# Differential-attention layer: queue of deferred sub-layer-norm steps, and how it is drained between the last head and the output projection

A Trainium2 kernel in Tile, reviewed for correctness before it was run.

## The reference

~~~python
import math
import jax
import jax.numpy as jnp
from jax import lax
import numpy as np
D_MODEL = 1024
BATCH = 1
SEQ = 1024
DEPTH = 2
N_EVEN = (DEPTH + 1) // 2
N_ODD = DEPTH // 2
Q_BLOCK = 128
RMS_EPS = 1e-6
NEG_INF = -1e30
FOX_HEADS = 8
FOX_HEAD_DIM = 64
FOX_WIDTH = FOX_HEADS * FOX_HEAD_DIM
FORGET_BIAS_MEAN = 3.0
MLA_HEADS = 8
MLA_NOPE_DIM = 64
MLA_ROPE_DIM = 32
MLA_V_DIM = 64
MLA_Q_RANK = 384
MLA_KV_RANK = 256
ROPE_THETA = 10000.0
EVEN_IN_WIDTH = 3 * FOX_WIDTH + FOX_HEADS + MLA_Q_RANK + MLA_KV_RANK + MLA_ROPE_DIM
EVEN_MIX_WIDTH = FOX_WIDTH + MLA_HEADS * MLA_V_DIM
DIFF_HEADS = 8
DIFF_HEAD_DIM = 64
DIFF_V_DIM = 2 * DIFF_HEAD_DIM
ODD_IN_WIDTH = 4 * DIFF_HEADS * DIFF_HEAD_DIM + DIFF_HEADS * DIFF_V_DIM
ODD_MIX_WIDTH = DIFF_HEADS * DIFF_V_DIM
D_FF = 2816
CONV_WIDTH = 3
kernel_name = 'hybrid_fox_mla_diffattn_convffn_trunk'
def _rms_norm(x, g):
    xf = x.astype(jnp.float32)
    y = xf * lax.rsqrt(jnp.mean(xf * xf, axis=-1, keepdims=True) + RMS_EPS)
    return (y * g.astype(jnp.float32)).astype(x.dtype)
def _rope_tables(seq, dim, dtype):
    inv = ROPE_THETA ** (-jnp.arange(0, dim, 2, dtype=jnp.float32) / dim)
    ang = jnp.arange(seq, dtype=jnp.float32)[:, None] * inv[None, :]
    return jnp.cos(ang).astype(dtype), jnp.sin(ang).astype(dtype)
def _apply_rope(x, cos, sin):
    x1, x2 = jnp.split(x, 2, axis=-1)
    return jnp.concatenate([x1 * cos - x2 * sin, x1 * sin + x2 * cos], axis=-1)
def _alibi_slopes(n):
    return 2.0 ** (-8.0 * jnp.arange(1, n + 1, dtype=jnp.float32) / n)
def _causal_mask(s0, seq):
    qpos = s0 + jnp.arange(Q_BLOCK)
    kpos = jnp.arange(seq)
    return qpos[:, None] >= kpos[None, :], (qpos[:, None] - kpos[None, :]).astype(jnp.float32)
def _merge_blocks(o):
    o = jnp.moveaxis(o, 0, 1)
    return o.reshape(o.shape[0], -1, o.shape[3] * o.shape[4])
def _fox_attention(q, k, v, log_f):
    seq, dh = q.shape[1], q.shape[3]
    c = jnp.cumsum(log_f, axis=1).transpose(0, 2, 1)
    scale = dh ** -0.5
    def block(i):
        s0 = i * Q_BLOCK
        qb = lax.dynamic_slice_in_dim(q, s0, Q_BLOCK, axis=1)
        cq = lax.dynamic_slice_in_dim(c, s0, Q_BLOCK, axis=2)
        mask, _ = _causal_mask(s0, seq)
        logits = jnp.einsum('bqhd,bkhd->bhqk', qb, k).astype(jnp.float32) * scale
        logits = logits + cq[..., :, None] - c[..., None, :]
        logits = jnp.where(mask, logits, NEG_INF)
        p = jax.nn.softmax(logits, axis=-1).astype(v.dtype)
        return jnp.einsum('bhqk,bkhd->bqhd', p, v)
    return _merge_blocks(lax.map(block, jnp.arange(seq // Q_BLOCK)))
def _mla_attention(q_nope, q_rope, k_nope, k_rope, v):
    seq = q_nope.shape[1]
    scale = (MLA_NOPE_DIM + MLA_ROPE_DIM) ** -0.5
    def block(i):
        s0 = i * Q_BLOCK
        qn = lax.dynamic_slice_in_dim(q_nope, s0, Q_BLOCK, axis=1)
        qr = lax.dynamic_slice_in_dim(q_rope, s0, Q_BLOCK, axis=1)
        mask, _ = _causal_mask(s0, seq)
        logits = (jnp.einsum('bqhd,bkhd->bhqk', qn, k_nope)
                  + jnp.einsum('bqhr,bkr->bhqk', qr, k_rope)).astype(jnp.float32) * scale
        logits = jnp.where(mask, logits, NEG_INF)
        p = jax.nn.softmax(logits, axis=-1).astype(v.dtype)
        return jnp.einsum('bhqk,bkhd->bqhd', p, v)
    return _merge_blocks(lax.map(block, jnp.arange(seq // Q_BLOCK)))
def _diff_attention(q1, q2, k1, k2, v, lam, slopes):
    seq, dh = q1.shape[1], q1.shape[3]
    scale = dh ** -0.5
    def block(i):
        s0 = i * Q_BLOCK
        q1b = lax.dynamic_slice_in_dim(q1, s0, Q_BLOCK, axis=1)
        q2b = lax.dynamic_slice_in_dim(q2, s0, Q_BLOCK, axis=1)
        mask, dist = _causal_mask(s0, seq)
        alibi = -slopes[:, None, None] * dist[None]
        l1 = jnp.einsum('bqhd,bkhd->bhqk', q1b, k1).astype(jnp.float32) * scale + alibi
        l2 = jnp.einsum('bqhd,bkhd->bhqk', q2b, k2).astype(jnp.float32) * scale + alibi
        p = (jax.nn.softmax(jnp.where(mask, l1, NEG_INF), axis=-1)
             - lam * jax.nn.softmax(jnp.where(mask, l2, NEG_INF), axis=-1)).astype(v.dtype)
        return jnp.einsum('bhqk,bkhd->bqhd', p, v)
    return _merge_blocks(lax.map(block, jnp.arange(seq // Q_BLOCK)))
def _even_mixer(h, w_in, b_forget, q_norm, w_uq, kv_norm, w_ukv, w_out, cos, sin):
    bsz, seq, _ = h.shape
    proj = h @ w_in
    cuts = np.cumsum([FOX_WIDTH, FOX_WIDTH, FOX_WIDTH, FOX_HEADS, MLA_Q_RANK, MLA_KV_RANK]).tolist()
    fq, fk, fv, fg, c_q, c_kv, k_r = jnp.split(proj, cuts, axis=-1)
    shp = (bsz, seq, FOX_HEADS, FOX_HEAD_DIM)
    log_f = jax.nn.log_sigmoid((fg + b_forget).astype(jnp.float32))
    fox_out = _fox_attention(fq.reshape(shp), fk.reshape(shp), fv.reshape(shp), log_f)
    q = (_rms_norm(c_q, q_norm) @ w_uq).reshape(bsz, seq, MLA_HEADS, MLA_NOPE_DIM + MLA_ROPE_DIM)
    q_nope, q_rope = jnp.split(q, [MLA_NOPE_DIM], axis=-1)
    q_rope = _apply_rope(q_rope, cos[:, None, :], sin[:, None, :])
    kv = (_rms_norm(c_kv, kv_norm) @ w_ukv).reshape(bsz, seq, MLA_HEADS, MLA_NOPE_DIM + MLA_V_DIM)
    k_nope, v = jnp.split(kv, [MLA_NOPE_DIM], axis=-1)
    k_rope = _apply_rope(k_r, cos, sin)
    mla_out = _mla_attention(q_nope, q_rope, k_nope, k_rope, v)
    return jnp.concatenate([fox_out, mla_out], axis=-1) @ w_out
def _odd_mixer(h, w_in, lq1, lk1, lq2, lk2, subln, w_out, slopes, lambda_init):
    bsz, seq, _ = h.shape
    qk_w = DIFF_HEADS * 2 * DIFF_HEAD_DIM
    q, k, v = jnp.split(h @ w_in, [qk_w, 2 * qk_w], axis=-1)
    q = q.reshape(bsz, seq, DIFF_HEADS, 2, DIFF_HEAD_DIM)
    k = k.reshape(bsz, seq, DIFF_HEADS, 2, DIFF_HEAD_DIM)
    v = v.reshape(bsz, seq, DIFF_HEADS, DIFF_V_DIM)
    f32 = jnp.float32
    lam = (jnp.exp(jnp.sum(lq1.astype(f32) * lk1.astype(f32)))
           - jnp.exp(jnp.sum(lq2.astype(f32) * lk2.astype(f32))) + lambda_init)
    o = _diff_attention(q[..., 0, :], q[..., 1, :], k[..., 0, :], k[..., 1, :], v, lam, slopes)
    o = o.reshape(bsz, seq, DIFF_HEADS, DIFF_V_DIM)
    o = _rms_norm(o, subln) * (1.0 - lambda_init)
    return o.reshape(bsz, seq, ODD_MIX_WIDTH) @ w_out
def _causal_dwconv(a, w, b):
    seq = a.shape[1]
    ap = jnp.pad(a, ((0, 0), (CONV_WIDTH - 1, 0), (0, 0)))
    out = b
    for tap in range(CONV_WIDTH):
        out = out + ap[:, tap:tap + seq] * w[tap]
    return out
def _conv_ffn(h, w_up, conv_w, conv_b, w_down):
    gate, val = jnp.split(h @ w_up, [D_FF], axis=-1)
    act = jax.nn.gelu(_causal_dwconv(gate, conv_w, conv_b), approximate=True)
    return (act * val) @ w_down
def setup_inputs(seed: int = 0) -> dict:
    key = jax.random.key(seed)
    ks = jax.random.split(key, 23)
    f32 = jnp.float32
    def nrm(k, shape, scale):
        return jax.random.normal(k, shape, f32) * scale
    def gain(k, shape):
        return 1.0 + nrm(k, shape, 0.1)
    return {
        'x': nrm(ks[0], (BATCH, SEQ, D_MODEL), 1.0),
        'norm_mix_pre': gain(ks[1], (DEPTH, D_MODEL)),
        'norm_mix_post': gain(ks[2], (DEPTH, D_MODEL)),
        'norm_ffn_pre': gain(ks[3], (DEPTH, D_MODEL)),
        'norm_ffn_post': gain(ks[4], (DEPTH, D_MODEL)),
        'even_w_in': nrm(ks[5], (N_EVEN, D_MODEL, EVEN_IN_WIDTH), D_MODEL ** -0.5),
        'even_b_forget': FORGET_BIAS_MEAN + nrm(ks[6], (N_EVEN, FOX_HEADS), 0.5),
        'even_q_norm': gain(ks[7], (N_EVEN, MLA_Q_RANK)),
        'even_w_uq': nrm(ks[8], (N_EVEN, MLA_Q_RANK, MLA_HEADS * (MLA_NOPE_DIM + MLA_ROPE_DIM)), MLA_Q_RANK ** -0.5),
        'even_kv_norm': gain(ks[9], (N_EVEN, MLA_KV_RANK)),
        'even_w_ukv': nrm(ks[10], (N_EVEN, MLA_KV_RANK, MLA_HEADS * (MLA_NOPE_DIM + MLA_V_DIM)), MLA_KV_RANK ** -0.5),
        'even_w_out': nrm(ks[11], (N_EVEN, EVEN_MIX_WIDTH, D_MODEL), EVEN_MIX_WIDTH ** -0.5),
        'odd_w_in': nrm(ks[12], (N_ODD, D_MODEL, ODD_IN_WIDTH), D_MODEL ** -0.5),
        'odd_lambda_q1': nrm(ks[13], (N_ODD, DIFF_HEAD_DIM), 0.1),
        'odd_lambda_k1': nrm(ks[14], (N_ODD, DIFF_HEAD_DIM), 0.1),
        'odd_lambda_q2': nrm(ks[15], (N_ODD, DIFF_HEAD_DIM), 0.1),
        'odd_lambda_k2': nrm(ks[16], (N_ODD, DIFF_HEAD_DIM), 0.1),
        'odd_subln': gain(ks[17], (N_ODD, DIFF_V_DIM)),
        'odd_w_out': nrm(ks[18], (N_ODD, ODD_MIX_WIDTH, D_MODEL), ODD_MIX_WIDTH ** -0.5),
        'ffn_w_up': nrm(ks[19], (DEPTH, D_MODEL, 2 * D_FF), D_MODEL ** -0.5),
        'ffn_conv_w': nrm(ks[20], (DEPTH, CONV_WIDTH, D_FF), CONV_WIDTH ** -0.5),
        'ffn_conv_b': nrm(ks[21], (DEPTH, D_FF), 0.02),
        'ffn_w_down': nrm(ks[22], (DEPTH, D_FF, D_MODEL), D_FF ** -0.5),
    }
def reference(x, norm_mix_pre, norm_mix_post, norm_ffn_pre, norm_ffn_post,
              even_w_in, even_b_forget, even_q_norm, even_w_uq, even_kv_norm, even_w_ukv, even_w_out,
              odd_w_in, odd_lambda_q1, odd_lambda_k1, odd_lambda_q2, odd_lambda_k2, odd_subln, odd_w_out,
              ffn_w_up, ffn_conv_w, ffn_conv_b, ffn_w_down):
    cos, sin = _rope_tables(x.shape[1], MLA_ROPE_DIM, x.dtype)
    slopes = _alibi_slopes(DIFF_HEADS)
    for layer in range(DEPTH):
        i = layer // 2
        h = _rms_norm(x, norm_mix_pre[layer])
        if layer % 2 == 0:
            m = _even_mixer(h, even_w_in[i], even_b_forget[i], even_q_norm[i], even_w_uq[i],
                            even_kv_norm[i], even_w_ukv[i], even_w_out[i], cos, sin)
        else:
            lambda_init = 0.8 - 0.6 * math.exp(-0.3 * layer)
            m = _odd_mixer(h, odd_w_in[i], odd_lambda_q1[i], odd_lambda_k1[i], odd_lambda_q2[i],
                           odd_lambda_k2[i], odd_subln[i], odd_w_out[i], slopes, lambda_init)
        x = x + _rms_norm(m, norm_mix_post[layer])
        h = _rms_norm(x, norm_ffn_pre[layer])
        f = _conv_ffn(h, ffn_w_up[layer], ffn_conv_w[layer], ffn_conv_b[layer], ffn_w_down[layer])
        x = x + _rms_norm(f, norm_ffn_post[layer])
    return x
_drawn_inputs = setup_inputs
def setup_inputs(seed=0):
    import zlib
    import numpy as np
    out = dict(_drawn_inputs(seed))
    spreads = {}
    factors = {'odd_lambda_k1': 2.951, 'ffn_conv_b': 3.415, 'odd_lambda_k2': 3.269}
    for name, (base, spread) in spreads.items():
        noise = np.random.default_rng([zlib.crc32(name.encode()), seed]).standard_normal(out[name].shape)
        drawn = base * np.exp(spread * noise) if base else spread * noise
        out[name] = jnp.asarray(drawn.astype(out[name].dtype))
    for name, factor in factors.items():
        out[name] = (out[name] * factor).astype(out[name].dtype)
    return out
~~~

## The kernel before

This version produced NaN or inf:

~~~text
NonfiniteError: oT1_101 has 16384 nan elements, 25%
~~~

Parts that the change does not touch are left out, as marked.

~~~python
import math
from contextlib import ExitStack
from itertools import chain
import concourse.bass as bass
import concourse.tile as tile
from concourse import mybir
from concourse.masks import make_identity
from concourse._compat import with_exitstack
F32 = mybir.dt.float32
F32R = mybir.dt.float32r
I32 = mybir.dt.int32
BF16 = mybir.dt.bfloat16
AF = mybir.ActivationFunctionType
ALU = mybir.AluOpType
PSUM = bass.MemoryType.PSUM
DRAM = bass.MemoryType.DRAM
P = 128
S = 1024
D = 1024
KT = 8
FF = 2816
NF = 22
NP = 11
TAIL = 5
FOX_DENSE = (21, 21, 16, 16, 21, 21, 5, 13)
DIFF_DENSE = (29, 31, 28, 32, 30, 30, 28, 25)
GRAIN = 1
LAG = 8
NA = 2
PP = 1
WU = 16
VB = ("mm", "mm", "S", "S") * 2
LV = 1
AH = (1, 1)
VT = "Q"
SB = 4
P2T = "mm"
MLA_DENSE = (8, 8, 6, 6, 6, 7, 18, 18)
HALF = 512
EPS = 1e-6
BIG = 3.0e38
LAMBDA_INIT = 0.8 - 0.6 * math.exp(-0.3)
MLA_SCALE = 96.0 ** -0.5
C_CW = 0
C_CB = 132
C_SUB = 176
C_QN = 177
C_KVN = 180
C_BF = 182
NCOL = 183
# ... lines 51 to 53 left out
def trunk(ctx: ExitStack, tc: tile.TileContext, a: dict):
    nc = tc.nc
    sb = ctx.enter_context(tc.tile_pool(name="sb", bufs=1))
    ps = ctx.enter_context(tc.tile_pool(name="ps", bufs=1, space=PSUM))
    dr = ctx.enter_context(tc.tile_pool(name="dr", bufs=1, space=DRAM))
    BUFS = dict(X=14, Q=18, T=6, raw=2, WL=8)
    SHAPE = dict(X=[P, 4, HALF], Q=[P, HALF], T=[P, 1024], raw=[P, 1024], WL=[P, HALF])
# ... lines 61 to 64 left out
    def buf(tag, name):
        return sb.tile(SHAPE[tag], F32, tag=tag, name=nm(name), bufs=BUFS[tag])
    PB = dict(S=2, mm=2, tr=3, pv=1)
    def bank(tag, n=HALF):
        return ps.tile([P, n], F32, tag=tag, name=nm("ps" + tag), bufs=PB[tag])
    def small(n, tag, bufs=SB):
        return sb.tile([P, n], F32, tag=tag, name=nm(tag), bufs=bufs)
    def ostage(name, n=256, bufs=1):
        return sb.tile([P, n], F32, tag="os" + name, name=nm("os" + name), bufs=bufs)
    ident = sb.tile([P, P], F32, tag="ident", name="ident")
    make_identity(nc, ident)
    ones = sb.tile([P, P], F32, tag="ones", name="ones")
    nc.vector.memset(ones, 1.0)
    epsc = sb.tile([P, 1], F32, tag="eps", name="eps")
    nc.vector.memset(epsc, EPS)
    cols = sb.tile([P, NCOL], F32, tag="cols", name="cols")
    maskd = sb.tile([P, P], F32, tag="maskd", name="maskd")
    warm = sb.tile([P, 1], F32, tag="warm", name="warm")
# ... lines 83 to 86 left out
    xd = [a["x"]] + [dr.tile([S, D], F32, tag=f"xd{i}", name=f"xd{i}") for i in range(3)] + [a["out"]]
    cn_d = dr.tile([5, P, S], F32, tag="cn_d", name="cn_d")
    kr_d = dr.tile([2, 32, S], F32, tag="kr_d", name="kr_d")
    cr_d = dr.tile([2, S], F32, tag="cr_d", name="cr_d")
    ck_d = dr.tile([8, S], F32, tag="ck_d", name="ck_d")
    oT_d = [dr.tile([2, 8, P, S], F32, tag=f"oT{i}", name=f"oT{i}") for i in range(2)]
    u_d = [{n: dr.tile([NP, P, HALF], F32, tag=f"u{n}{i}", name=f"u{n}{i}") for n in ("A11", "A12", "A22", "S1", "S2", "S3", "S4")}
# ... lines 94 to 109 left out
    def mm3(out, prods, first, last):
        n = len(prods)
        for j, (l, r) in enumerate(prods):
# ... lines 113 to 115 left out
            if pace["after"] is not None:
                tc.add_manual_dep(ins, pace["after"].name, behind, reason="pace")
# ... lines 118 to 253 left out
    def scores(prods, i, t, bias, scale=-1.0, diag=None):
        W = (i + 1) * P
# ... lines 256 to 278 left out
    PTQ = {i: sb.tile([P, HALF], F32, tag=f"pt{i}", name=f"pt{i}") for i in range(2)}
# ... lines 280 to 444 left out
    def ffn_up(layer, H):
        prepped = {}
        def prep(f):
# ... lines 448 to 452 left out
            A = {}
# ... lines 454 to 477 left out
        def run_a(f):
            A = prepped[f]
            return prod("S", A["S4"], H["B22"]), prod("tr", A["S3"], H["T3"])
        def run_b(f, p3, p7):
            A = prepped.pop(f)
# ... lines 483 to 539 left out
        for i, f in enumerate(order):
            for g in order[:NA] if i == 0 else order[max(i, NA):i + 1]:
                if g not in pa:
                    pa[g] = run_a(g)
            y[f] = run_b(f, *pa.pop(f))
            if i % 2:
                spill(f - NP, y.pop(f - NP), y.pop(f))
            if i + 2 < NF:
                prep(order[i + 2])
    def ffn_down(layer, fin_e, fin_a, fin_b):
# ... lines 550 to 574 left out
        def prod(an, bn, tags, between=(), tail=0):
# ... lines 576 to 582 left out
            for g0 in range(0, NP, 2):
# ... lines 584 to 600 left out
                if between:
                    between.pop(0)()
            for mt in range(4):
                for g, t in held:
# ... lines 605 to 736 left out
    def fox_head(h, r):
# ... lines 738 to 740 left out
        for j in (3, 2, 1, 0):
            pts = []
            for i in (2 * j, 2 * j + 1):
                W = (i + 1) * P
# ... lines 745 to 795 left out
    def mla_v(g):
        wvm = wload(a["ukv_v"][g], 512)
        if True:
            for half in range(2):
                V = buf("X", "Vm")
# ... lines 801 to 848 left out
    def mla_head(h, r):
        K = 96 if h % 2 == 0 else 128
        done = 0.0
        for j in (3, 2, 1, 0):
            pts = []
            for i in (2 * j, 2 * j + 1):
                W = (i + 1) * P
                t = buf("T", "t")
                qs = slice((i % 4) * P, (i % 4 + 1) * P)
                mn = scores(lambda half, w: hl(tuple(x[:K, qs] for x in r["q"][i // 4]), tuple(x[:K, :w] for x in r["k"][half])),
                            i, t, tmask[:, (7 - i) * P:], -MLA_SCALE)
                li = softmax_exp(t, W, mn)
                nc.gpsimd.tensor_scalar(t[:, :W], t[:, :W], li, 1.0, ALU.mult, ALU.mult)
                pts.append(t)
                done += W / 9216
                yield done
            done = yield from pv64(pts, 2 * j, vblk(vm, h), h % 2, oT_d[0], 4 + h // 2, done)
    part = {}
    dense = chain(named("v1", mla_v(1)), *(named(f"m{p}", mla_qk(p)) for p in range(1, 4)),
                  out_first(a["e_out"], oT_d[0], part))
    ready.add("m0")
    for h in range(8):
        until(dense, f"m{h // 2}", *(["v1"] if h == 4 else []))
        weave(mla_head(h, mqk[h // 2][h % 2]), dense, MLA_DENSE[h])
    def mixer_end(layer, w_src, oT, part, rest=None):
        B, xqs, sse = {}, {}, {}
        gq = buf("X", "gains").rearrange("p (j a) c -> p j (a c)", j=2)
        gpost = gain_bc(a["g_mix_post"][layer], gq[:, 0, :])
        gpre = gain_bc(a["g_ffn_pre"][layer], gq[:, 1, :])
        def fin_0(m):
            xqs[m] = xq_pair("T")
            x_load(m, 2 * layer, xqs[m])
        def fin_e(m, n, src):
            sse[m] = post_early(n, src, gpost, xqs[m][1][:, :HALF])
        def fin_a(m, n, late, early):
            post_late(m, n, late, sse[m], early, gpost, 2 * layer, xqs[m], PP)
            pre_norm_a(xqs[m], gpre)
        def fin_b(m):
            pre_norm_b(xqs.pop(m), ffn_in_evac(B, m))
        up = ffn_up(layer, B)
        out_second(w_src, oT, part, fin_0, fin_e, fin_a, fin_b, lambda n: next(up), rest)
        ffn_in_sums(B)
        run(up)
    def ffn_end(layer, last):
        hT = {}
        gq = buf("X", "gains").rearrange("p (j a) c -> p j (a c)", j=2)
        gpost = gain_bc(a["g_ffn_post"][layer], gq[:, 0, :])
        gpre = None if last else gain_bc(a["g_mix_pre"][layer + 1], gq[:, 1, :])
        xqs, sse = {}, {}
        def fin_e(m, n, src):
            sse[m] = post_early(n, src, gpost, ostage("o", bufs=2).bitcast(BF16))
        def fin_a(m, n, late, early):
            xqs[m] = xq_pair("X")
            x_load(m, 2 * layer + 1, xqs[m])
            post_late(m, n, late, sse[m], early, gpost, 2 * layer + 1, xqs[m], last, last)
            if not last:
                pre_norm_a(xqs[m], gpre)
        def fin_b(m):
            if not last:
                pre_norm_b(xqs.pop(m), hT_evac(hT, m))
        ffn_down(layer, fin_e, fin_a, fin_b)
        return hT
    run(dense)
    mixer_end(0, a["e_out"], oT_d[0], part)
    hT = ffn_end(0, False)
    lv = buf("T", "lv")
    nc.sync.dma_start(lv[:, 0:256], a["lamv"].partition_broadcast(P))
    ls = sb.tile([P, 4], F32, tag="ls", name="ls")
    for j in range(2):
        nc.vector.tensor_tensor(lv[:, 256 + 64 * j:320 + 64 * j], lv[:, 128 * j:128 * j + 64], lv[:, 128 * j + 64:128 * j + 128], ALU.mult)
        nc.vector.tensor_reduce(ls[:, j:j + 1], lv[:, 256 + 64 * j:320 + 64 * j], mybir.AxisListType.X, ALU.add)
    nc.scalar.activation(ls[:, 0:2], ls[:, 0:2], AF.Exp)
    nc.vector.tensor_tensor(ls[:, 2:3], ls[:, 1:2], ls[:, 0:1], ALU.subtract)
    nc.vector.tensor_scalar(ls[:, 2:3], ls[:, 2:3], -LAMBDA_INIT, None, ALU.add)
    nlam = ls[:, 2:3]
    nc.vector.tensor_scalar(ls[:, 3:4], cols[:, C_SUB:C_SUB + 1], 1.0 - LAMBDA_INIT, None, ALU.mult)
    subg = ls[:, 3:4]
    def diff_v(gr, tag="WL"):
        wv = []
        for kp in range(2):
            wv += wload(a["oin_v"][gr, kp], 1024, tag)
        V = dv[gr]
        for half in (0, 1):
            v = V[half] = buf("X", "vd")
            for mp in range(2):
                o = bank("mm")
                for mi in range(2):
                    ms = slice((2 * mp + mi) * P, (2 * mp + mi + 1) * P)
                    for k in range(KT):
                        wk = tuple(t[:, (k % 2) * 256:(k % 2 + 1) * 256] for t in wv[k // 2])
                        mm3(o[:, mi * 256:(mi + 1) * 256], hl(hk(hT, half, k, ms), wk), k == 0, k == KT - 1)
                        if k % (2 * GRAIN) == 2 * GRAIN - 1 and (mi == 0 or k < KT - 1):
                            yield
                ov = o.rearrange("p (m c) -> p m c", m=2)
                hi, lo = v[:, 2 * mp:2 * mp + 2, 0:256], v[:, 2 * mp:2 * mp + 2, 256:512]
                nc.scalar.copy(R(hi), ov)
                nc.vector.tensor_tensor(R(lo), ov, hi, ALU.subtract)
                if mp:
                    ready.add((gr, half))
                yield
    dv = [{} for _ in range(4)]
    dqk = [[] for _ in range(8)]
    diff_qk = lambda h: qk_pair(dqk[h], a["oin_T"][h], a["oin_T"][8 + h], hT, 0.125 * 2.0 ** (h + 1),
                               *([] if h else [(("q", 0), ("k", 0), ("q", 1), ("k", 1))]))
    def sub_a(h, halves, l):
        n = len(halves)
        sc = bank(SUBB, 4 * n)
        for i, half in enumerate(halves):
            for c in range(2):
                sq = ostage("hl"[c])
                nc.scalar.activation(sq, osub[:, half, c * 256:(c + 1) * 256], AF.Square)
                for m in range(2):
                    b = 4 * i + 2 * c + m
                    nc.tensor.matmul(sc[:, b:b + 1], sq[:, m * P:(m + 1) * P], ones[:, 0:1], start=True, stop=True)
        r, rhl = small(8, "r8", 2)[:, :4 * n], small(16, "rhl", 2)
        rh, rl = rhl[:, :4 * n], rhl[:, 8:8 + 4 * n]
        l = l[:, 4 * halves[0]:4 * halves[0] + 4 * n]
        nc.vector.scalar_tensor_tensor(l, l, EPS, l, ALU.mult, ALU.mult)
        rstd_newton(sc, 1.0 / P, r, l)
        nc.vector.tensor_copy(R(rh), r)
        nc.vector.tensor_tensor(rl, r, rh, ALU.subtract)
        return [lambda i=i, half=half: sub_b(h, half, osub[:, half, :], rh[:, 4 * i:4 * i + 4], rl[:, 4 * i:4 * i + 4])
                for i, half in enumerate(halves)]
    def sub_b(h, half, o, rh, rl):
        eng = nc.vector if h == 7 and LV else nc.gpsimd
        for c in range(2):
            dh, dl = ostage("h"), ostage("l")
            for m in range(2):
                ms, mc = slice(m * P, (m + 1) * P), slice(2 * c + m, 2 * c + m + 1)
                eng.tensor_scalar(R(dh[:, ms]), ident, rh[:, mc], 1.0, ALU.mult, ALU.mult)
                eng.tensor_scalar(R(dl[:, ms]), ident, rl[:, mc], 1.0, ALU.mult, ALU.mult)
            rb = bank(SUBB, 256)
            nc.tensor.matmul(rb, ones_r, R(dh), start=True, stop=False)
            nc.tensor.matmul(rb, ones_r, R(dl), start=False, stop=True)
            oc = o[:, c * 256:(c + 1) * 256]
            nc.vector.scalar_tensor_tensor(oc, oc, subg, rb, ALU.mult, ALU.mult)
            oh, ol = ostage("o", bufs=2), ostage("o", bufs=2)
            split(oc, oh, ol, eng)
            qs = slice(half * HALF + c * 256, half * HALF + (c + 1) * 256)
            nc.sync.dma_start(oT_d[1][0, h, :, qs], oh)
            nc.sync.dma_start(oT_d[1][1, h, :, qs], ol)
    def diff_head(h, maps, V, pend):
        hc = (h % 2) * P
        done, l1s = 0.0, small(8, "l1", 2)
        for j in (3, 2, 1, 0):
            i0 = 2 * j
            pts = []
            for i in (i0, i0 + 1):
                W = (i + 1) * P
                lc = l1s[:, i:i + 1]
                es = []
                for r in maps:
                    t = buf("T", "t")
                    mn = scores(lambda half, w: qk2(r, i, half, w), i, t, dist[:, (7 - i) * P:], -(2.0 ** -(h + 1)))
                    rs = softmax_exp(t, W, mn, None if es else lc)
                    es.append(t)
                    done += W / 18432
                    if len(es) < 2:
                        yield done
                f = small(1, "f")
                nc.vector.tensor_scalar(f, rs, lc, nlam, ALU.mult, ALU.mult)
                nc.vector.scalar_tensor_tensor(es[0][:, :W], es[1][:, :W], f, es[0][:, :W], ALU.mult, ALU.add)
                pts.append(es[0])
                yield done
            if pend:
                pend[:0] = pend.pop(0)() or []
            ov = bank("pv", 256)
            nb = i0 + 2
            for kb in range(0, nb, 2):
                if j == 3 and kb == 4 and pend:
                    pend.pop(0)()
                for (b, hi, lo, c0) in p_transpose(pts, i0, kb):
                    v = V[b // 4][:, b % 4, :]
                    mm3(ov[:, c0:256], hl((v[:, hc:hc + P], v[:, 256 + hc:256 + hc + P]), (hi, lo)), b == 0, b == nb - 1)
                    done += (256 - c0) / 9216
                if kb + 2 < nb:
                    yield done
            o = osub[:, j // 2, :]
            nc.scalar.copy(o[:, (j % 2) * 256:(j % 2 + 1) * 256], ov)
            if h == 7 and j % 2 == 0:
                pend.append(lambda half=j // 2: sub_a(h, [half], l1s))
            elif j == 0:
                pend.append(lambda: sub_a(h, [0, 1], l1s))
            yield done
    values, maps = diff_v(0, VT), diff_qk(0)
    while (0, 0) not in ready:
        next(values)
    while not dqk[0] or 0 not in dqk[0][0]["k"]:
        next(maps)
    run(values)
    run(maps)
    PTQ["t"] = buf("X", "ptq")
    misc = buf("X", "distq")
    dist = misc[:, 0:2, :].rearrange("p a c -> p (a c)")
    osub = misc[:, 2:4, :]
    nc.sync.dma_start(dist, a["dist"])
    pend = []
    SUBB = "tr"
    part = {}
    dense = chain(*(named(f"d{n}", diff_qk(n)) if n < 8 else named(f"v{n - 8}", diff_v(n - 8)) for n in (1, 9, 2, 3, 10, 4, 5, 11, 6, 7)),
                  out_first(a["o_out"], oT_d[1], part))
    ready.update(("d0", "v0"))
    for h in range(8):
        until(dense, f"d{h}", f"v{h // 2}")
        weave(diff_head(h, dqk[h], dv[h // 2], pend), dense, DIFF_DENSE[h])
    pend.pop(0)()
    def rest():
        while pend:
            pend[:0] = pend.pop(0)() or []
    run(dense)
    mixer_end(1, a["o_out"], oT_d[1], part, rest)
    ffn_end(1, True)
def _layout(inp):
    import numpy as np
    f = np.float32
    c = np.ascontiguousarray
    def tiles(w, n, width=128):
        k = w.shape[0] // 128
        return c(w.reshape(k, 128, n, width).transpose(2, 1, 0, 3))
    def rows(w, per):
        k = w.shape[0] // 128
        return c(w.reshape(k // per, per, 128, w.shape[1]).transpose(0, 2, 1, 3))
    o = {}
    o["x"] = c(inp["x"].reshape(S, D))
    for name, src in (("g_mix_pre", "norm_mix_pre"), ("g_mix_post", "norm_mix_post"),
                      ("g_ffn_pre", "norm_ffn_pre"), ("g_ffn_post", "norm_ffn_post")):
        o[name] = c(inp[src])
    w = inp["even_w_in"][0]
    o["ein_T"] = tiles(np.concatenate([w[:, :1024], w[:, 1544:2184]], 1), 13).reshape(13, 128, 1024)
    kr = w[:, 2184:2216]
    misc = np.concatenate([kr, kr[:, 16:], kr[:, :16], w[:, 1536:1544]], 1)
    o["ein_misc"] = c(misc.reshape(8, 128, 72).transpose(1, 0, 2)).reshape(128, 576)
    o["ein_v"] = rows(w[:, 1024:1536], 2).reshape(4, 128, 1024)
    uq = inp["even_w_uq"][0].reshape(384, 8, 96)
    uq = np.concatenate([uq[:, :, :64].reshape(384, 512), uq[:, :, 64:80].reshape(384, 128), uq[:, :, 80:].reshape(384, 128)], 1)
    o["uq"] = tiles(uq, 6).reshape(6, 128, 384)
    ukv = inp["even_w_ukv"][0].reshape(256, 8, 128)
    o["ukv_k"] = tiles(c(ukv[:, :, :64]).reshape(256, 512), 4).reshape(4, 128, 256)
    o["ukv_v"] = tiles(c(ukv[:, :, 64:]).reshape(256, 512), 2, 256).reshape(2, 128, 512)
    o["e_out"] = c(inp["even_w_out"][0]).reshape(8, 128, 1024)
    o["o_out"] = c(inp["odd_w_out"][0]).reshape(8, 128, 1024)
    w = inp["odd_w_in"][0]
    o["oin_T"] = tiles(w[:, :2048], 16).reshape(16, 128, 1024)
    v = w[:, 2048:].reshape(2, 4, 128, 4, 256)
    o["oin_v"] = c(v.transpose(3, 0, 2, 1, 4)).reshape(4, 2, 128, 1024)
    up = inp["ffn_w_up"].reshape(2, 8, 128, 2, NF, 128)
    o["ffn_up"] = c(up.transpose(0, 4, 3, 2, 1, 5)).reshape(2, NF, 2, 128, 1024)
    o["ffn_down"] = c(inp["ffn_w_down"].reshape(2, NF, 128, 1024))
    cols = np.zeros((128, NCOL), f)
    cols[:, C_CW:C_CW + 132] = inp["ffn_conv_w"].reshape(2, 3, NF, 128).transpose(3, 0, 1, 2).reshape(128, 132)
    cols[:, C_CB:C_CB + 44] = inp["ffn_conv_b"].reshape(2, NF, 128).transpose(2, 0, 1).reshape(128, 44)
    cols[:, C_SUB] = inp["odd_subln"][0]
    cols[:, C_QN:C_QN + 3] = inp["even_q_norm"][0].reshape(3, 128).T
    cols[:, C_KVN:C_KVN + 2] = inp["even_kv_norm"][0].reshape(2, 128).T
    cols[:8, C_BF] = inp["even_b_forget"][0]
    o["cols"] = cols
    o["lamv"] = c(np.concatenate([inp["odd_lambda_q1"][0], inp["odd_lambda_k1"][0], inp["odd_lambda_q2"][0], inp["odd_lambda_k2"][0]]))
    inv = (f(10000.0) ** (-np.arange(0, 32, 2, dtype=f) / f(32))).astype(f)
    ang = (np.arange(S, dtype=f)[:, None] * inv[None, :]).astype(f)
    cos, sin = np.cos(ang).astype(f).T, np.sin(ang).astype(f).T
    o["rope_q"] = c(np.stack([np.tile(cos, (8, 1)), np.tile(sin, (8, 1))]))
    o["rope_k"] = c(np.concatenate([cos, cos, -sin, sin]))
    p_, j_ = np.arange(128)[:, None], np.arange(1024)[None, :]
    dist = (p_ + 896 - j_).astype(f)
    o["tmask"] = np.where(dist >= 0, f(0), f(-1e30)).astype(f)
    o["maskd"] = c(o["tmask"][:, 896:])
    o["dist"] = np.where(dist >= 0, -dist, f(-1e30)).astype(f)
    return o
def kernel(**inputs):
    import numpy as _np
    import concourse.bacc as _bacc
    import concourse.tile as _tile
    from concourse import mybir as _mybir
    from concourse.bass_utils import run_bass_kernel_spmd as _run
    lay = _layout({k: _np.asarray(v) for k, v in inputs.items()})
    nc = _bacc.Bacc("TRN2", target_bir_lowering=False, num_devices=1)
    arrays, args = {}, {}
    for name, arr in lay.items():
        arrays[f"in_{name}_dram"] = arr
        args[name] = nc.dram_tensor(f"in_{name}_dram", arr.shape, _mybir.dt.from_np(arr.dtype), kind="ExternalInput").ap()
    args["out"] = nc.dram_tensor("out_0_dram", (S, D), _mybir.dt.float32, kind="ExternalOutput").ap()
    with _tile.TileContext(nc, schedule_with_timeline_sim=True, auto_bufs=True) as tc:
        trunk(tc, args)
    r = _run(nc, [arrays], core_ids=[0])
    return r.results[0]["out_0_dram"].reshape(1, S, D)
~~~

## The change

The sub-layer norm of each differential-attention head is deferred through the list `pend`, so that it overlaps the next head's scores and P·V work. `sub_a` computes the reciprocal RMS and returns the `sub_b` steps that scale, split and store each half of the head's output. The change removes the separate call after the head loop. Whatever head 7 leaves in the queue is now drained, with the steps it returns, by `rest()` inside the output projection.

~~~diff
--- before.py
+++ after.py
@@ -1050,9 +1050,8 @@
     ready.update(("d0", "v0"))
     for h in range(8):
         until(dense, f"d{h}", f"v{h // 2}")
         weave(diff_head(h, dqk[h], dv[h // 2], pend), dense, DIFF_DENSE[h])
-    pend.pop(0)()
     def rest():
         while pend:
             pend[:0] = pend.pop(0)() or []
     run(dense)
~~~

## The check

The check is the build for the chip, then a run in the instruction-level simulator with its race detector on. The run must end, and the outputs must be finite and agree with the reference within bounds. The ways it can end:

A. it passes
B. a data race: two accesses to the same memory (SBUF, PSUM or DRAM) that nothing orders, a PSUM bank conflict among them
C. a semaphore race: a wait that different increments can meet, or an increment or clear that is not ordered with a wait and can change what the wait sees
D. deadlock or hang: instructions wait on each other for ever, whether the build finds the cycle, the simulator stops, or the run times out
E. NaN or inf turns up in an output or on the way
F. wrong values: finite, but they differ from the reference by more than the check allows
G. a read of memory that was never written or still holds another tile's data, or an access out of bounds
H. the build refuses the kernel: no space, an operand or instruction that the hardware rules do not allow, or a check of the builder such as low-precision accumulation
I. the chip stops the program with an error

## The review, before the run

**What the edit repairs.** During head 7 the queue goes as follows.
- At j=2 it receives `sub_a(7,[1])`. At j=1 that runs and leaves one `sub_b`, which runs at j=0.
- The end of j=0 appends `sub_a(7,[0])`.
- The old `pend.pop(0)()` ran that entry and dropped the list it returned. `oT_d[1][:,7,:,0:512]` was therefore never stored.

The reported NaN fits. 16384 of 65536 elements is one head in four of a [128, 4, 128] read. With the line gone, `rest()` pops `sub_a`, pushes its `sub_b` to the front and runs it. Provided `out_second` calls `rest` before it reads half 0, this NaN is closed. That code is not shown, but it takes `rest` for this purpose.

**Resources of the later drain.**
- `sub_a` takes one "tr" bank and `sub_b` takes two more, one after the other, out of three. Each is read and released without waiting on the projection.
- "r8", "rhl" and "l1" have two slots each, and at most two are live.
- `misc` (tag X) now lives until `rest` runs. A slot cycle with the early FFN tiles is possible but unlikely.
- Tile orders all of these accesses, so no race is expected.

**`sub_a` indices.** `b = 4*i+2*c+m` matches the column order of `l1s` for `[0,1]` and for a single half. With n=1, `rhl` uses columns 0:4 and 8:12, all written. Each `sc` column is a single start/stop matmul, so cleared bits lose nothing. The `EPS*l*l` term matches outputs that are still scaled by l1.

**`sub_b` indices.** The diagonal-times-ones broadcast and the `qs` slices are right.

**Lifetime of `osub`, which deserves the least trust.** There is one `osub`, [128, 2, 512], for all heads. Heads 0 to 6 queue `sub_a(h,[0,1])` only at j=0. Trace head h+1:
- j=3: `pend[:0] = pend.pop(0)() or []` runs `sub_a(h)`, giving `[sub_b half 0, sub_b half 1]` in the order of `enumerate(halves)`.
- j=3, kb=4: `pend.pop(0)()` runs half **0**.
- End of j=3: `o = osub[:, j // 2, :]` is half **1**, and `nc.scalar.copy(o[:, 256:512], ov)` writes head h+1's queries 768..1023 there.
- j=2: the `if pend` line runs `sub_b(h, 1)`, which reads `osub[:,1,:]`. Columns 0:256 are still head h's, but columns 256:512 already hold head h+1's.

So `oT_d[1][:,h,:,768:1024]` receives head h+1's output scaled by head h's rstd, for h = 0..6. In addition, `scalar_tensor_tensor(oc, oc, subg, rb, ...)` works in place. Head h+1's block is therefore already multiplied by `subg` and head h's rstd before its own `sub_a` squares it. Head 7's block also suffers: head 6's late `sub_b` scales it at j=2, before `sub_a(7,[1])`, so `subg` is applied twice.

Running half 1 first would have been safe, because half 0 is overwritten only at the end of j=1. The list is ascending, so the unsafe order is the one executed.

Tile cannot repair this. It preserves the read-after-write order of the trace, and that order is the wrong one. No race, unwritten read or non-finite value arises: every byte is written and finite.

**Size of the error.** Rows 768..1023 of the odd mixer have seven of eight heads replaced by a neighbour's data. After the post norm that is an error of order one on a quarter of the rows, and the second FFN carries it on. No rounding tolerance covers it. The earlier version had the same fault, but its NaN read stopped the run before any comparison.

**Chances.** A 6%, B 1%, C 1%, D 4%, E 4%, F 81%, G 1%, H 1%, I 1%.

Forecast: F

## The result

The version gave wrong values.

~~~text
output 0 (1, 1024, 1024): relative error 3.769e-01 (under 2e-2 is asked for); farthest at (0, 807, 193): 1.234092354774475 for -7.179845809936523
~~~

## The repair

A later version passed the same check. Against the failing version:

~~~diff
--- before.py
+++ after.py
@@ -962,19 +962,19 @@
                     nc.tensor.matmul(sc[:, b:b + 1], sq[:, m * P:(m + 1) * P], ones[:, 0:1], start=True, stop=True)
         r, rhl = small(8, "r8", 2)[:, :4 * n], small(16, "rhl", 2)
         rh, rl = rhl[:, :4 * n], rhl[:, 8:8 + 4 * n]
         l = l[:, 4 * halves[0]:4 * halves[0] + 4 * n]
         nc.vector.scalar_tensor_tensor(l, l, EPS, l, ALU.mult, ALU.mult)
         rstd_newton(sc, 1.0 / P, r, l)
         nc.vector.tensor_copy(R(rh), r)
         nc.vector.tensor_tensor(rl, r, rh, ALU.subtract)
         return [lambda i=i, half=half: sub_b(h, half, osub[:, half, :], rh[:, 4 * i:4 * i + 4], rl[:, 4 * i:4 * i + 4])
-                for i, half in enumerate(halves)]
+                for i, half in reversed(list(enumerate(halves)))]
     def sub_b(h, half, o, rh, rl):
         eng = nc.vector if h == 7 and LV else nc.gpsimd
         for c in range(2):
             dh, dl = ostage("h"), ostage("l")
             for m in range(2):
                 ms, mc = slice(m * P, (m + 1) * P), slice(2 * c + m, 2 * c + m + 1)
                 eng.tensor_scalar(R(dh[:, ms]), ident, rh[:, mc], 1.0, ALU.mult, ALU.mult)
                 eng.tensor_scalar(R(dl[:, ms]), ident, rl[:, mc], 1.0, ALU.mult, ALU.mult)
             rb = bank(SUBB, 256)
~~~

## Why

**The fault.** One tile, `osub` = `misc[:, 2:4, :]`, holds the unnormalised output of every head. The deferred norm steps of head h run inside head h+1, which overwrites `osub` as it goes. The order in which the two halves are processed must therefore keep ahead of the overwriting, and it does not.

Head h+1 walks `for j in (3, 2, 1, 0)` and ends each trip with `nc.scalar.copy(o[:, (j % 2) * 256:(j % 2 + 1) * 256], ov)`, where `o = osub[:, j // 2, :]`. Half 1 is overwritten first: columns 256:512 at the end of j=3, columns 0:256 at the end of j=2. Half 0 follows at the ends of j=1 and j=0.

`sub_a(h, [0, 1], l1s)` returned its steps `for i, half in enumerate(halves)`, so half 0 came first. For h = 0..6 the order was:

1. Head h+1, j=3, `if pend`: `sub_a(h)` runs and leaves [half 0, half 1].
2. j=3, `kb == 4`: `sub_b` of half 0 runs.
3. End of j=3: head h+1 writes `osub[:, 1, 256:512]`.
4. j=2, `if pend`: `sub_b` of half 1 runs. Its c=0 part still finds head h's data. Its c=1 part finds head h+1's.

For half 1 and c=1, `qs` is 512+256 to 512+512. So `oT_d[1][:, h, :, 768:1024]` of heads 0 to 6 is stored from the next head's output, scaled with head h's `r`.

The multiply by `subg` and `rb` is in place, so it also scales the next head's block before that head's own `sub_a` squares it. For heads 1 to 6 this spoils `r` in those columns. For head 7, whose half 1 is normalised in its own j=1 and j=0 trips, the row factor is renormalised away apart from the `EPS` term, but `subg` is applied twice.

**The message.** The farthest error is at row 807, inside 768..1023. This is the last layer, and the causal convolution carries errors only to later rows, so by the reference's arithmetic this fault does not reach rows below 768, rounding aside. If the relative error is a ratio of norms over the output, 0.3769 on a quarter of the rows means about 0.75 within them, if all rows have similar norms. That fits wrong data in most heads. The definition of the measure is not printed.

Every byte involved is written and finite, and every access follows the traced order. Nothing but the comparison could object.

**The change under review.** Removing `pend.pop(0)()` is not the cause. That call ran `sub_a(7, [0])` and dropped the step it returned, so head 7's half 0 was not stored from there. With it gone, the NaN is gone and the run reaches the comparison. By the code, the ordering fault was already present before.

**The repair.** `reversed(list(enumerate(halves)))` is its only line. Half 1's `sub_b` now runs at `kb == 4` of j=3, traced before the copy that ends j=3. Half 0's runs at the `if pend` line of j=2, and half 0 is first overwritten at the end of j=1. Each `i` stays paired with its `half`, so the column slices of `rh` and `rl` are unchanged. The one-element lists of head 7 are unaffected. This cures the fault, because the later overwrite must now wait for the read.

**Not settled.** No per-row errors are printed, and the shares of the swapped data and of the spoiled scale were not separated.

## On a chip

The chip would be expected to give wrong values in rows 768..1023 in the same way. The instructions are issued in an order that reads `osub` after its overwrite, and correct synchronisation only preserves that order; this rests on the code.

## The review in hindsight

The review forecast F and named the cause. The deciding step was tracing two orders side by side with column numbers: the queue order "in the order of `enumerate(halves)`", and the write "End of j=3: `o = osub[:, j // 2, :]` is half **1**". From these it derived `oT_d[1][:,h,:,768:1024]` for h = 0..6, and the reported row 807 lies in that range.

It also stated that "Running half 1 first would have been safe, because half 0 is overwritten only at the end of j=1". That is the repair. It further explained why the earlier run could not show the fault: the NaN stopped it before any comparison.

There is no real flaw in the chain. The statement that the NaN is closed depended on where `out_second` calls `rest`, in lines left out. The review said so, and the finite result bears it out.

## What to carry to other kernels

When work on a shared buffer is deferred into the next trip of a loop, write the order in which the next trip overwrites the buffer beside the order in which the deferred steps read it, with column ranges. Check that each read comes before the write that replaces its columns. Automatic dependency tracking preserves the written order even when that order is wrong, so such a fault may show only in a comparison of values. When a change removes a NaN, check the neighbouring code as well, because the earlier failure can hide a finite error behind it.
